# Layer-0 conv_in projection: gate evacuation moved from VectorE to ScalarE, with ScalarE's rounding loop unrolled to twelve tiles

A Trainium2 kernel in raw Bass, reviewed for correctness before it was run.

## The reference

~~~python
import jax, jax.numpy as jnp
from jax import lax
import numpy as np
D_MODEL = 1024
BATCH = 1
SEQ = 256
DEPTH = 2
N_MIXERS = 2
N_CONV_LAYERS = (DEPTH + 1) // 2
N_POOL_LAYERS = DEPTH // 2
CONV_WIDTH = 3
POOL_WINDOWS = (2, 4, 8, 16)
N_POOL_GROUPS = len(POOL_WINDOWS)
POOL_GROUP_W = D_MODEL // N_POOL_GROUPS
N_KEYS = 128
N_EXPERTS = N_KEYS * N_KEYS
PEER_HEADS = 8
PEER_TOPK = 16
D_QUERY = 256
D_HALF = D_QUERY // 2
TOK_CHUNK = 128
N_MOD = 6
EPS = 1e-6
kernel_name = "hybrid_shortconv_pool_peer_adaln"
def rmsnorm(x, g):
    xf = x.astype(jnp.float32)
    y = xf * lax.rsqrt(jnp.mean(xf * xf, axis=-1, keepdims=True) + EPS)
    return (y * g.astype(jnp.float32)).astype(x.dtype)
def modulate(h, shift, scale):
    return h * (1.0 + scale[:, None, :]) + shift[:, None, :]
def short_conv_mixer(h, w_in, conv_w, w_out):
    S = h.shape[1]
    proj = h @ w_in
    b_gate, c_gate, u = jnp.split(proj, 3, axis=-1)
    v = c_gate * u
    vp = jnp.pad(v, ((0, 0), (CONV_WIDTH - 1, 0), (0, 0)))
    conv = conv_w[0] * vp[:, 0:S]
    for k in range(1, CONV_WIDTH):
        conv = conv + conv_w[k] * vp[:, k:k + S]
    return (b_gate * conv) @ w_out
def pool_mixer(h, w_in, w_grp, scale, w_out):
    B, S, D = h.shape
    u = (h @ w_in).reshape(B, S, N_POOL_GROUPS, POOL_GROUP_W)
    cs = jnp.cumsum(u.astype(jnp.float32), axis=1)
    t = jnp.arange(S)
    pooled = []
    for g, w in enumerate(POOL_WINDOWS):
        cg = cs[:, :, g]
        lag = jnp.pad(cg, ((0, 0), (w, 0), (0, 0)))[:, :S]
        cnt = jnp.minimum(t + 1, w).astype(jnp.float32)[None, :, None]
        pooled.append((cg - lag) / cnt)
    pooled = jnp.stack(pooled, axis=2).astype(u.dtype) - u
    z = jnp.einsum('bsgi,gio->bsgo', pooled, w_grp).reshape(B, S, D) * scale
    return z @ w_out
def peer_ffn(h, w_q, k1, k2, u_tab, v_tab):
    B, S, D = h.shape
    T = B * S
    ht = h.reshape(T, D)
    q = (ht @ w_q).reshape(T, PEER_HEADS, 2, D_HALF)
    s1 = jnp.einsum('thd,nd->thn', q[:, :, 0], k1)
    s2 = jnp.einsum('thd,nd->thn', q[:, :, 1], k2)
    v1, i1 = lax.top_k(s1, PEER_TOPK)
    v2, i2 = lax.top_k(s2, PEER_TOPK)
    cand = (v1[..., :, None] + v2[..., None, :]).reshape(T, PEER_HEADS, PEER_TOPK * PEER_TOPK)
    sc, flat = lax.top_k(cand, PEER_TOPK)
    e1 = jnp.take_along_axis(i1, flat // PEER_TOPK, axis=-1)
    e2 = jnp.take_along_axis(i2, flat % PEER_TOPK, axis=-1)
    idx = e1 * N_KEYS + e2
    gate = jax.nn.softmax(sc.astype(jnp.float32), axis=-1).astype(h.dtype)
    n_chunks = T // TOK_CHUNK
    def block(args):
        xc, ic, gc = args
        ug = u_tab[ic]
        act = jax.nn.gelu(jnp.einsum('td,thkd->thk', xc, ug), approximate=False)
        vg = v_tab[ic]
        return jnp.einsum('thk,thkd->td', gc * act, vg)
    out = lax.map(block, (ht.reshape(n_chunks, TOK_CHUNK, D),
                          idx.reshape(n_chunks, TOK_CHUNK, PEER_HEADS, PEER_TOPK),
                          gate.reshape(n_chunks, TOK_CHUNK, PEER_HEADS, PEER_TOPK)))
    return out.reshape(B, S, D)
def setup_inputs(seed: int = 0) -> dict:
    key = jax.random.key(seed)
    ks = jax.random.split(key, 20)
    D = D_MODEL
    nrm = lambda k, shape, s: jax.random.normal(k, shape, jnp.float32) * s
    inv = D ** -0.5
    return {
        "x": nrm(ks[0], (BATCH, SEQ, D), 1.0),
        "c": nrm(ks[1], (BATCH, D), 1.0),
        "norm1_g": 1.0 + nrm(ks[2], (DEPTH, D), 0.05),
        "norm2_g": 1.0 + nrm(ks[3], (DEPTH, D), 0.05),
        "w_mod": nrm(ks[4], (DEPTH, D, N_MOD * D), 0.5 * inv),
        "b_mod": nrm(ks[5], (DEPTH, N_MOD * D), 0.02),
        "conv_w_in": nrm(ks[6], (N_CONV_LAYERS, D, 3 * D), inv),
        "conv_w": nrm(ks[7], (N_CONV_LAYERS, CONV_WIDTH, D), CONV_WIDTH ** -0.5),
        "conv_w_out": nrm(ks[8], (N_CONV_LAYERS, D, D), inv),
        "pool_w_in": nrm(ks[9], (N_POOL_LAYERS, D, D), inv),
        "pool_w_grp": nrm(ks[10], (N_POOL_LAYERS, N_POOL_GROUPS, POOL_GROUP_W, POOL_GROUP_W), POOL_GROUP_W ** -0.5),
        "pool_scale": 1.0 + nrm(ks[11], (N_POOL_LAYERS, D), 0.1),
        "pool_w_out": nrm(ks[12], (N_POOL_LAYERS, D, D), inv),
        "peer_w_q": nrm(ks[13], (DEPTH, D, PEER_HEADS * D_QUERY), inv),
        "peer_k1": nrm(ks[14], (DEPTH, N_KEYS, D_HALF), D_HALF ** -0.5),
        "peer_k2": nrm(ks[15], (DEPTH, N_KEYS, D_HALF), D_HALF ** -0.5),
        "peer_u": nrm(ks[16], (DEPTH, N_EXPERTS, D), inv),
        "peer_v": nrm(ks[17], (DEPTH, N_EXPERTS, D), 0.5),
        "final_g": 1.0 + nrm(ks[18], (D,), 0.05),
    }
def reference(x, c, norm1_g, norm2_g, w_mod, b_mod, conv_w_in, conv_w, conv_w_out,
              pool_w_in, pool_w_grp, pool_scale, pool_w_out,
              peer_w_q, peer_k1, peer_k2, peer_u, peer_v, final_g):
    c_act = jax.nn.silu(c)
    for i in range(DEPTH):
        mod = c_act @ w_mod[i] + b_mod[i]
        sh1, sc1, g1, sh2, sc2, g2 = jnp.split(mod, N_MOD, axis=-1)
        h = modulate(rmsnorm(x, norm1_g[i]), sh1, sc1)
        j = i // N_MIXERS
        if i % N_MIXERS == 0:
            y = short_conv_mixer(h, conv_w_in[j], conv_w[j], conv_w_out[j])
        else:
            y = pool_mixer(h, pool_w_in[j], pool_w_grp[j], pool_scale[j], pool_w_out[j])
        x = x + g1[:, None, :] * y
        h = modulate(rmsnorm(x, norm2_g[i]), sh2, sc2)
        x = x + g2[:, None, :] * peer_ffn(h, peer_w_q[i], peer_k1[i], peer_k2[i], peer_u[i], peer_v[i])
    return rmsnorm(x, final_g)
_drawn_inputs = setup_inputs
def setup_inputs(seed=0):
    import zlib
    import numpy as np
    out = dict(_drawn_inputs(seed))
    spreads = {}
    factors = {}
    for name, (base, spread) in spreads.items():
        noise = np.random.default_rng([zlib.crc32(name.encode()), seed]).standard_normal(out[name].shape)
        drawn = base * np.exp(spread * noise) if base else spread * noise
        out[name] = __import__('jax').numpy.asarray(drawn.astype(out[name].dtype))
    for name, factor in factors.items():
        out[name] = (out[name] * factor).astype(out[name].dtype)
    return out
~~~

## The kernel before

This version passed the check below.

Parts that the change does not touch are left out, as marked.

~~~python
from contextlib import ExitStack
import concourse.bass as bass
from concourse import mybir
F32 = mybir.dt.float32
F32R = mybir.dt.float32r
BF16 = mybir.dt.bfloat16
U32 = mybir.dt.uint32
ALU = mybir.AluOpType
ACT = mybir.ActivationFunctionType
AX_X = mybir.AxisListType.X
P = 128
D = 1024
DC = D // P
T = 256
TC = T // P
LAYERS = 2
NEXT = 5
MODS = 6
HEADS = 8
KEYS = 128
TOPK = 16
HALF = KEYS // 2
EPS = 1e-6
RING = 4
AHEAD = 3
WINDOWS = (16, 8, 4, 2)
PAD = max(WINDOWS)
TAPS = 3
SET = 8
SETS = P // SET
PAIRS = SET // 2
TURN = 76
FIRST_SET = 80
BANKS = 4
FOLDS = BANKS + KEYS - FIRST_SET
PARTS = 3
CHUNK = 1024
CHUNKS = KEYS * P // CHUNK
WRING = 4
WTILES = 2
GROUPS = KEYS // WTILES
LOWEST = -3.0e38
C_C, C_N1, C_N2 = 0, 8, 24
C_BM = 40
C_CW = C_BM + LAYERS * MODS * DC
C_PS = C_CW + TAPS * DC
C_FG = C_PS + DC
C_IOTA = C_FG + DC
C_EYE = C_IOTA + P
C_CNT = C_EYE + P
SMALL = C_CNT + len(WINDOWS) * PAD
HEAD = [(1, 0, 1), (1, 1, 1), (1, 2, 2), (1, 4, 2), (1, 6, 2), (0, 0, 2), (0, 2, 2), (0, 4, 2), (0, 6, 1), (0, 7, 1)]
STREAM = [[("conv_in", 24), ("conv_out", 8), ("query", 16), ("up", KEYS), ("down", KEYS)],
# ... lines 54 to 72 left out
def program(nc, small, x_in, k_t, w_mod, conv_in, conv_out, query, up, down, pool_in, pool_group, pool_out,
            x_spill, out):
    AT, TILES = places()
# ... lines 76 to 80 left out
    with ExitStack() as ctx:
        def sb(name, shape, dt):
            return ctx.enter_context(nc.sbuf_tensor(name, shape, dt))
        def sem(name):
            return ctx.enter_context(nc.semaphore(name))
        A = sb("acts", [P, KEYS * T], F32)
# ... lines 87 to 107 left out
        table = [nc.dram_tensor(f"table{n}", (P * KEYS * P, 1), F32, kind="Internal").ap() for n in range(LAYERS)]
# ... lines 109 to 116 left out
        X = part(0, DC * T).rearrange("p (c t) -> p c t", c=DC)
# ... lines 118 to 133 left out
        Z = part(B0 + 2560, DC * T).rearrange("p (c t) -> p c t", c=DC)
        UP = part(B0 + 4864, DC * (PAD + T)).rearrange("p (c t) -> p c t", c=DC)
        W1 = part(B0 + 7168, 2 * (PAD + T)).rearrange("p (c t) -> p c t", c=2)
        W2 = part(B0 + 7936, 2 * (PAD + T)).rearrange("p (c t) -> p c t", c=2)
        WS = part(B0 + 8704, 2 * PAD).rearrange("p (c t) -> p c t", c=2)
        ROWS = TC * HEADS
        E = part(B0, TC * D).rearrange("p (tc n) -> p tc n", tc=TC)
        B1 = TURN * T
        Q = part(B1, 2 * HEADS * T).rearrange("p (n t) -> p n t", n=2 * HEADS)
        S = part(B1 + 4096, ROWS * 2 * KEYS)
        EQ = part(B1 + 8192, 2 * 2 * TOPK * TOPK)
        o = B1 + 9216
        SC = part(o, T)
        FL = part(o + 256, T).bitcast(U32)
        IDX = part(o + 512, 2 * T).bitcast(U32)
        AB = part(o + 1024, 4 * TOPK).bitcast(U32)
        EX = part(o + 1088, 2 * T)
        GT1 = part(o + 1600, P)
        PLACE = part(o + 1600 + P, TOPK)
        SUM = part(o + 1856, ROWS)
        RS = part(o + 1872, ROWS)
# ... lines 155 to 161 left out
        def psum(name, n):
            return ctx.enter_context(nc.psum_tensor(name, [P, n, 512], F32))
# ... lines 164 to 212 left out
        stored = sem("stored")
        def tile_row(s):
            return raw[:, s]
        def flat(t):
            return t[:].rearrange("p a b -> p (a b)")
        def side(m):
            return acc[:, m % 4] if m % 4 < 2 else ps[:, m % 4 - 2]
        def turned_back(c):
            b = (ps, acc)[c // 4]
            return b[:, c % 4 // 2, (c % 2) * T:(c % 2 + 1) * T]
        block = ctx.enter_context(nc.Block())
        @block.sync
        def _(sp):
# ... lines 226 to 228 left out
            def load(layer, name, j, s):
                n0 = AT[layer, name]
                static = isinstance(j, int)
                if not static or n0 + j >= RING:
                    sp.wait_ge(low_ready, j + (n0 - RING + 1))
                src = tiles_of[name, layer]
                src = src[j] if static else src[bass.ds(j, 1)].rearrange("a p n -> (a p) n")
                sp.dma_start(tile_row(s), src).then_inc(raw_full[s], 16)
            def load_mod(layer, m, k, t, slot):
                sp.wait_ge(mtile_used, t + 1)
                sp.dma_start(mtile[:, slot], w_mod[layer, k * P:(k + 1) * P, m * D:(m + 1) * D]
                             ).then_inc(mtile_in[slot], 16)
            for n, (m, k, ks) in enumerate(HEAD):
                if n == 2:
                    sp.dma_start(A[:, 0:DC * T], x_in).then_inc(x_in_s, 16)
                if n == len(HEAD) - 2:
                    load(0, "conv_in", 0, 0)
                sp.dma_start(mhead[:, m, k:k + ks],
                             w_mod[0, k * P:(k + ks) * P, m * D:(m + 1) * D].rearrange("(k p) n -> p k n", p=P)
# ... lines 248 to 251 left out
            for t in range(1, 32):
                if t < 24:
                    load(0, "conv_in", t, t % RING)
                elif t < 32:
                    load(0, "conv_out", t - 24, t % RING)
# ... lines 257 to 266 left out
            def run(layer, name, tiles, first=0):
                with sp.Fori(0, tiles // RING) as i:
                    for s in range(RING):
                        load(layer, name, i * RING + (first + s), s)
# ... lines 271 to 274 left out
            for layer in range(LAYERS):
# ... lines 276 to 291 left out
                if layer == 0:
                    for j in range(8):
                        load(0, "up", j, j % RING)
                        clear(0, (8 + j) * CHUNK)
                    with sp.Fori(0, CHUNKS // 2) as i:
                        for s in range(RING):
                            load(0, "up", i * RING + (8 + s), s)
# ... lines 299 to 311 left out
                else:
# ... lines 313 to 318 left out
                    for q in range(8):
                        if q >= RING:
                            load(0, "down", HALF + q, q % RING)
                        if q < NEXT:
                            sp.wait_ge(next_used, q + 1)
                            sp.dma_start(ntile[:, q], w_mod[1, 0:P, q * D:(q + 1) * D]).then_inc(next_in[q], 16)
                    with sp.Fori(0, DC - 1) as i:
                        for q in range(8):
                            load(0, "down", i * 8 + (HALF + 8 + q), q % RING)
# ... lines 328 to 335 left out
        def _(pool):
# ... lines 337 to 358 left out
            for layer in range(LAYERS):
# ... lines 360 to 363 left out
                for s in range(WRING):
                    if s == 1:
                        pool.wait_ge(product, AT[layer, "down"] + RING)
                    fetch(layer, 0, s, layer * GROUPS - WRING + s + 1 if layer else None)
                with pool.Fori(0, GROUPS // WRING - 1) as i:
                    for s in range(WRING):
                        fetch(layer, i + 1, s, i * WRING + (layer * GROUPS + s + 1))
        @block.scalar
        def _(act):
            act.sem_inc(evac_act, 2)
            act.sem_inc(evac_dve, 2)
            def round_tile(n, s):
                act.wait_ge(product, n + 1)
                nc.scalar.activation(flat(high[s]), tile_row(s), ACT.Copy).then_inc(high_ready, 1)
            def arrived(k, s):
                act.wait_ge(raw_full[s], k * 16)
            def ahead(i, n0, s):
                t = s + AHEAD
                arrived(i + (n0 // RING + t // RING + 1), t % RING)
                round_tile(i * RING + (n0 + t), t % RING)
            def second_half(i, n, bank_, to):
                act.wait_ge(product, i * RING + (n + 1 + RING))
                nc.scalar.activation(to, bank_[:, T:2 * T], ACT.Copy).then_inc(half_out, 1)
            def load_table(func):
                warm_count[0] += 1
# ... lines 389 to 393 left out
            def norm(k):
# ... lines 395 to 397 left out
                        square(c)
                elif k % 2:
                    act.dma_start(x_spill, flat2(X)).then_inc(spilled, 16)
                act.wait_ge(stat_done, k + 1)
                nc.scalar.activation(sd, gp[:, 0, 0:TC], ACT.Sqrt, bias=eps[:, 0:1],
                                     scale=1.0 / D).then_inc(sd_done, 1)
                if k == 4:
                    return
                if k == 0:
                    for n in range(AHEAD):
                        arrived(1, n)
                        nc.scalar.activation(flat(high[n]), tile_row(n), ACT.Copy).then_inc(high_ready, 1)
                shift = mod[:, (3 * (k % 2)) * DC:(3 * (k % 2) + 1) * DC]
                act.wait_ge(mod_taken, (2, 5, 7, 8)[k])
                for c in range(DC):
                    act.wait_ge(xr_done, DC * k + c + 1)
                    nc.scalar.activation(mov_h[:, c], xr[:, c], ACT.Identity,
                                         bias=shift[:, c:c + 1]).then_inc(mh_done, 1)
            def flat2(v):
                return v.rearrange("p c t -> p (c t)")
            def split_z(free, ready):
                for c in range(DC):
                    act.wait_ge(*free(c))
                    act.wait_ge(*ready(c))
                    nc.scalar.activation(mov_h[:, c], Z[:, c], ACT.Copy).then_inc(mh_done, 1)
            def only_round(n0, tiles):
                with act.Fori(0, tiles // RING) as i:
                    for s in range(RING):
                        ahead(i, n0, s)
            def round_and_square(n0, evac0):
                for c in range(DC + 1):
                    if c < DC:
                        ahead(c // RING, n0, c % RING)
                    if c:
                        act.wait_ge(evac_dve, 2 + evac0 + c)
                        nc.scalar.activation(sq[:, c - 1], X[:, c - 1], ACT.Square).then_inc(sq_done, 1)
            act.dma_start(keys, k_t[0]).then_inc(keys_in, 16)
            act.wait_ge(small_in, 16)
            nc.scalar.activation(ctmp[:], sm[:, C_C:C_C + DC], ACT.Exp, scale=-1.0).then_inc(cexp, 1)
            act.wait_ge(const_ready, 2)
            load_table(ACT.Sqrt)
            for layer in range(LAYERS):
                norm_k = 2 * layer
                norm(norm_k)
                if layer == 0:
                    only_round(AT[0, "conv_in"], 24)
                    split_z(lambda c: (freed, c + 1), lambda c: (evac_dve, 2 + 3 * (c + 1)))
                    round_and_square(AT[0, "conv_out"], 24)
                else:
                    n0 = AT[1, "pool_in"]
                    for j in range(8):
                        ahead(j // RING, n0, j % RING)
                        act.wait_ge(product, n0 + j + 1 + RING)
                        nc.scalar.activation(UP[:, j, PAD:PAD + T], ps[:, j % 2, 0:T], ACT.Copy).then_inc(evac_dve, 1)
                    split_z(lambda c: (product, AT[1, "pool_group"] + RING), lambda c: (z_ready, c + 1))
                    n0 = AT[1, "pool_group"]
                    for j in range(4):
                        ahead(0, n0, j)
                        act.wait_ge(product, n0 + j + 1 + RING)
                        for c in range(2 * j, 2 * j + 2):
                            nc.scalar.activation(mov_h[:, c], ps[:, j % 2, (c % 2) * T:(c % 2 + 1) * T], ACT.Copy,
                                                 scale=sm[:, C_PS + c:C_PS + c + 1]).then_inc(mh_done, 1)
                    round_and_square(AT[1, "pool_out"], 44)
                norm(norm_k + 1)
                n0 = AT[layer, "query"]
                load_table(ACT.Gelu)
                for s in range(RING):
                    ahead(0, n0, s)
                    if s < 2:
                        act.wait_ge(product, n0 + s + 1 + RING)
                        nc.scalar.activation(A[:, B1 + s * T:B1 + (s + 1) * T], ps[:, s, 0:T], ACT.Copy
                                             ).then_inc(evac_act, 1)
                    else:
                        second_half(0, n0 + s, ps[:, s % 2], A[:, B1 + s * T:B1 + (s + 1) * T])
                with act.Fori(0, 16 // RING - 1) as i:
                    for s in range(RING):
                        ahead(i, n0 + RING, s)
                        second_half(i, n0 + RING + s, ps[:, s % 2],
                                    A[:, bass.ds(i * (RING * T) + (B1 + (RING + s) * T), T)])
                act.wait_ge(evac_act, 2 + layer * (16 + KEYS) + 16)
                act.wait_ge(spilled, 16 * (layer + 1))
                n0 = AT[layer, "up"]
                def gelu(i, first, s):
                    ahead(i, n0 + first, s)
                    act.wait_ge(product, i * RING + (n0 + first + s + 1 + RING))
                    nc.scalar.activation(A[:, bass.ds(i * (RING * T) + (first + s) * T, T)],
                                         ps[:, s % 2, 0:T], ACT.Gelu).then_inc(evac_act, 1)
                def gelus(first, trips):
                    with act.Fori(0, trips) as i:
                        for s in range(RING):
                            gelu(i, first, s)
                for n in range(8):
                    gelu(0, n - n % RING, n % RING)
                    act.wait_ge(score_done, 8 * layer + n + 1)
                    if n == 0:
                        act.wait_ge(gate2_used, DC * (layer + 1))
                    nc.scalar.activation(S[:, n * 512:(n + 1) * 512], gp[:, n % 2, :], ACT.Copy
                                         ).then_inc(score_out, 1)
                exps = {(HEADS + 1) * p + 11: p for p in range(HEADS)}
# ... lines 497 to 514 left out
                trips = (KEYS - FIRST_SET) // RING - 2
                with act.Fori(0, trips) as i:
                    for s in range(RING):
                        ahead(i, n0 + FIRST_SET + RING, s)
# ... lines 519 to 524 left out
                def weight(g, s, group):
                    act.wait_ge(weighed, group + (layer * GROUPS + 1))
                    nc.scalar.activation(mov_h[:, s], A[:, bass.ds(g * T, T)] if not isinstance(g, int)
                                         else A[:, g * T:(g + 1) * T], ACT.Copy).then_inc(wh_ready, 1)
                for j in range(KEYS - RING, KEYS):
                    if j == KEYS - 1:
# ... lines 531 to 539 left out
                for j in range(KEYS - RING, KEYS):
                    last_gelu(j)
                n0 = AT[layer, "down"]
                for half in range(2):
                    first = half * HALF
                    act.wait_ge(weighted, (2 * layer + half + 1) * SETS)
                    for s in range(2 if half == 0 else 0, AHEAD):
                        if half == 0:
                            act.wait_ge(block_left, layer * RING + s + 1)
                        else:
                            act.wait_ge(product, n0 + first + s + 1)
                        weight(first + s, s, (first + s) // WTILES)
                    with act.Fori(0, HALF // RING - 1) as i:
                        for s in range(RING):
                            ahead(i, n0 + first, s)
                            weight(i * RING + (first + s + AHEAD), (s + AHEAD) % RING, i * (RING // WTILES) + (first + s + AHEAD) // WTILES)
                    last = n0 + first + HALF - RING
                    if half == 1:
# ... lines 558 to 563 left out
                def evac(b):
                    act.wait_ge(acc_done, 3 * layer + b + 1)
                    nc.scalar.activation(E[:, b % 2, (b // 2) * 512:(b // 2 + 1) * 512], acc[:, b, :], ACT.Copy
                                         ).then_inc(acc_out_act, 1)
                def squares(c0):
# ... lines 569 to 582 left out
        def _(dve):
# ... lines 584 to 587 left out
            def rest_of(n):
                if n < TILES:
                    dve.wait_ge(high_ready, n + 1)
                    nc.vector.tensor_tensor(flat(low[n % RING]), tile_row(n % RING),
                                            flat(high[n % RING]).bitcast(F32), ALU.subtract).then_inc(low_ready, 1)
            def slot(n):
                rest_of(n + AHEAD)
            dve.wait_ge(cexp, 1)
            link(nc.vector.tensor_scalar(ctmp[:], ctmp[:], 1.0, None, ALU.add))
# ... lines 597 to 624 left out
            def norm(k, shift_last=None):
# ... lines 626 to 646 left out
                if k == 2:
                    rest_of(AT[1, "pool_in"] + 1)
                dve.wait_ge(spread_done, k + 1)
                if k < 4:
# ... lines 651 to 676 left out
            def split_z(c0=0, c1=DC):
                for c in range(c0, c1):
                    moved[0] += 1
                    dve.wait_ge(mh_done, moved[0])
                    nc.vector.tensor_tensor(mov_l[:, c], Z[:, c], mov_h[:, c].bitcast(F32),
                                            ALU.subtract).then_inc(ml_done, 1)
            def bank(n0, j):
                slot(n0 + j)
                dve.wait_ge(product, n0 + j + 1 + RING)
                return ps[:, j % 2, 0:T]
            def use_mtile(m, k, t, slot_):
                dve.wait_ge(mtile_in[slot_], t)
                add_mod(m, mtile[:, slot_], k, False).then_inc(mtile_used, 1)
            def residual(n0, layer):
# ... lines 691 to 697 left out
                for c in range(DC):
                    slot(n0 + c)
                    if layer == 0:
                        dve.wait_ge(shift2_in[c % 2], (c // 2 + 1) * 16)
# ... lines 702 to 706 left out
                    if layer == 0 and c in (0, 4):
                        finish_mod(0, (2,) if c == 0 else (4,))
                    dve.wait_ge(product, n0 + c + 1 + RING)
                    nc.vector.scalar_tensor_tensor(X[:, c], ps[:, c % 2, 0:T], mod[:, 2 * DC + c:2 * DC + c + 1],
                                                   X[:, c], ALU.mult, ALU.add).then_inc(evac_dve, 1)
            def retrieval(layer, n0):
                tile = [0]
                def beside():
                    slot(n0 + tile[0])
                    tile[0] += 1
                def four(p):
# ... lines 718 to 867 left out
                    return v.unsqueeze(2).broadcast_to([P, PAIRS, n, 2])
                def number(a, b):
                    return iota[:, a:b].unsqueeze(1).broadcast_to([P, PAIRS, b - a, 2])
                eq = hot1[:, u, :, PARTS - 1]
                same = did(nc.vector.tensor_tensor(eq, number(half * HALF, (half + 1) * HALF), over(idx1, HALF),
                                                   ALU.is_equal))
                nc.vector.tensor_tensor(hot2[:, u], number(0, P), over(idx2, P), ALU.is_equal)
                need(same)
                parts = gate[:, k * PAIRS:(k + 1) * PAIRS].rearrange("p h n two -> p (h n) two")
                nc.vector.tensor_tensor(
                    hot1[:, u].rearrange("p h n e two -> p (h n) e two"),
                    eq.unsqueeze(2).broadcast_to([P, PAIRS, PARTS, HALF, 2]).rearrange("p h n e two -> p h n (e two)"),
                    parts.unsqueeze(2).broadcast_to([P, PAIRS * PARTS, HALF, 2]), ALU.mult).then_inc(hot1_ready, 1)
            def weigh(layer, half, k):
                u = k % 2
                dve.wait_ge(scattered, (2 * layer + half) * SETS + k + 1)
                a = A[:, half * B0:half * B0 + HALF * T].rearrange("p (g t) -> p g t", t=T)
                a = a[:, :, P + k * SET:P + (k + 1) * SET]
                g = gp[:, u, :].rearrange("p (t g) -> p g t", t=SET)
                nc.vector.tensor_tensor(a, a, g, ALU.mult).then_inc(weighted, 1)
            def weigh_first(layer, q):
                dve.wait_ge(wt_in[q % WRING], 16 * (layer * (GROUPS // WRING) + q // WRING + 1))
                a = A[:, WTILES * q * T:WTILES * (q + 1) * T].rearrange("p (g t) -> p g t", t=T)[:, :, 0:P]
                nc.vector.tensor_tensor(a, a, wt[q % WRING].rearrange("p (g t) -> p g t", t=P),
                                        ALU.mult).then_inc(weighed, 1)
            halves = [0]
            def fold(bank_, at):
                halves[0] += 1
                dve.wait_ge(half_out, halves[0])
                return nc.vector.tensor_tensor(A[:, at:at + T], bank_[:, 0:T], A[:, at:at + T], ALU.add)
            def two_sets(half, k):
                for n in range(2):
                    weigh(layer, half, k + n)
                for n in range(2, 4):
                    if k + n < SETS:
                        hots(half, k + n)
            for layer in range(LAYERS):
                if layer == 0:
                    norm(0, lambda: finish_mod(0, (0,)))
                    n0 = AT[0, "conv_in"]
                    link(nc.vector.memset(vp, 0.0))
                    dve.wait_ge(const_ready, 4)
                    for j in range(DC):
                        q = j % 2
                        w = [sm[:, C_CW + k * DC + j:C_CW + k * DC + j + 1] for k in range(TAPS)]
                        p = bank(n0, 3 * j)
                        nc.vector.tensor_copy(cs[:, q], p).then_inc(evac_dve, 1)
                        use_mtile(2, j, (j + 1) * 16, 0)
                        p = bank(n0, 3 * j + 1)
                        dve.wait_ge(evac_dve, 2 + 3 * j + 1)
                        nc.vector.tensor_tensor(vp[:, q, 2:2 + T], p, cs[:, q], ALU.mult).then_inc(evac_dve, 1)
                        dve.wait_ge(evac_dve, 2 + 3 * j + 2)
                        link(nc.vector.tensor_scalar(cv[:, 0], vp[:, q, 0:T], w[0], None, ALU.mult))
                        link(nc.vector.scalar_tensor_tensor(cv[:, 1], vp[:, q, 1:1 + T], w[1], cv[:, 0],
                                                            ALU.mult, ALU.add))
                        three = did(nc.vector.scalar_tensor_tensor(cv[:, 2], vp[:, q, 2:2 + T], w[2], cv[:, 1],
                                                                   ALU.mult, ALU.add))
                        slot(n0 + 3 * j + 2)
                        if j == DC - 1:
                            split_z(0, DC - 1)
                        dve.wait_ge(product, n0 + 3 * j + 3 + RING)
                        need(three)
                        nc.vector.tensor_tensor(Z[:, j], ps[:, (3 * j + 2) % 2, 0:T], cv[:, 2],
                                                ALU.mult).then_inc(evac_dve, 1)
                        if j == DC - 1:
                            split_z(DC - 1)
                        use_mtile(4, j, (j + 1) * 16, 1)
                        dve.wait_ge(mtile_used, 2 + 2 * j + 2)
                    residual(AT[0, "conv_out"], 0)
                    norm(1)
                else:
                    norm(2)
                    n0 = AT[1, "pool_in"]
                    link(nc.vector.memset(UP[:, :, 0:PAD], 0.0))
                    for g, w in enumerate(WINDOWS):
                        for j in (2 * g, 2 * g + 1):
                            slot(n0 + j)
                        dve.wait_ge(evac_dve, 2 + 32 + 2 * g + 2)
                        src, span, spare = UP[:, 2 * g:2 * g + 2], 1, [W1, W2]
                        end = PAD + T
                        while span < w:
                            dst = spare[0]
                            lo = 2 * span - 1
                            link(nc.vector.tensor_tensor(dst[:, :, lo:end], src[:, :, lo:end],
                                                         src[:, :, lo - span:end - span], ALU.add))
                            src, span, spare = dst, 2 * span, spare[::-1]
                        u = UP[:, 2 * g:2 * g + 2]
                        z = Z[:, 2 * g:2 * g + 2]
                        counts = sm[:, C_CNT + g * PAD:C_CNT + (g + 1) * PAD].unsqueeze(1).broadcast_to([P, 2, PAD])
                        link(nc.vector.tensor_tensor(WS, src[:, :, PAD:2 * PAD], counts, ALU.mult))
                        link(nc.vector.scalar_tensor_tensor(z, src[:, :, PAD:end], 1.0 / w, u[:, :, PAD:end],
                                                            ALU.mult, ALU.subtract))
# ... lines 960 to 962 left out
                    finish_mod(1, (2, 3))
                    n0 = AT[1, "pool_group"]
                    for j in range(4):
                        slot(n0 + j)
                        moved[0] += 2
                        dve.wait_ge(mh_done, moved[0])
                        for c in range(2 * j, 2 * j + 2):
                            nc.vector.scalar_tensor_tensor(
                                mov_l[:, c], ps[:, j % 2, (c % 2) * T:(c % 2 + 1) * T], sm[:, C_PS + c:C_PS + c + 1],
                                mov_h[:, c].bitcast(F32), ALU.mult, ALU.subtract).then_inc(ml_done, 1)
                        dve.wait_ge(ml_done, moved[0])
                        dve.sem_inc(evac_dve, 1)
                    finish_mod(1, (4,))
                    residual(AT[1, "pool_out"], 1)
                    norm(3)
                for j in range(16):
                    if j == 2:
                        dve.wait_ge(evac_act, 2 + layer * (16 + KEYS) + 2)
                    slot(AT[layer, "query"] + j)
                    if j >= 2:
                        fold(ps[:, j % 2], B1 + j * T).then_inc(evac_act, 1)
                    if j % 2:
                        k = j // 2
# ... lines 986 to 989 left out
                def low_weight(g):
                    if g < KEYS:
                        s = g % RING
                        dve.wait_ge(wh_ready, g + (layer * KEYS + 1))
                        nc.vector.tensor_tensor(mov_l[:, s], A[:, g * T:(g + 1) * T], mov_h[:, s].bitcast(F32),
                                                ALU.subtract).then_inc(wl_ready, 1)
                n0 = AT[layer, "up"]
                retrieval(layer, n0)
                hots(0, 0)
# ... lines 999 to 1001 left out
                for j in range(FIRST_SET, KEYS):
                    if j == KEYS - 1:
                        weigh_first(layer, 0)
                        for g in range(2):
                            low_weight(g)
                    slot(n0 + j)
                    fold(side(j - FIRST_SET), j * T).then_inc(folded, 1)
                    place = (j - FIRST_SET) % 6
# ... lines 1010 to 1015 left out
                    elif place == 0 and 0 < k < SETS:
                        hots(0, k + 1)
                n0 = AT[layer, "down"]
                weigh_first(layer, 1)
                low_weight(2)
# ... lines 1021 to 1023 left out
                for j in range(HALF):
                    slot(n0 + j)
                    if j + AHEAD < HALF:
                        low_weight(j + AHEAD)
                    if j + 2 < GROUPS:
                        weigh_first(layer, j + 2)
                    if j % 8 == (2 if j >= 8 else 3):
                        two_sets(1, j // 8 * 2)
                for g in range(AHEAD):
                    low_weight(HALF + g)
                for j in range(HALF - AHEAD):
                    slot(n0 + HALF + j)
                    low_weight(HALF + j + AHEAD)
                    i, q = j // 8, j % 8
                    if layer == 0 and q < NEXT:
# ... lines 1039 to 1056 left out
                for c in range(1, DC // 2):
# ... lines 1058 to 1060 left out
                    nc.vector.tensor_tensor(total, sq[:, 0] if c == 1 else total, sq[:, c],
                                            ALU.add).then_inc(half_done, 1)
                dve.wait_ge(product, n0 + KEYS + RING)
                evac(3)
                add_to_x(DC // 2)
                slot(n0 + KEYS - 3)
                dve.wait_ge(x_ready, DC * (layer + 1))
            norm(4)
        @block.tensor
        def _(pe):
            pe.sem_inc(product, RING)
            pe.wait_ge(const_ready, 3)
            sums = [0]
# ... lines 1074 to 1111 left out
            def first_two(layer, name, evac, evac0):
                late = name == "conv_in"
                pe.wait_ge(low_ready, AT[layer, name] + (1 if late else 2))
                pe.wait_ge(evac, evac0 + 2)
                def one(s, w, m, c, first, last):
                    return nc.tensor.matmul(ps[:, s, 0:T], w[s][:, c], m[:, c], start=first, stop=last)
                for c in range(DC):
                    pe.wait_ge(mh_done, moved[0] * DC + c + 1)
                    for s in range(2):
                        one(s, high, mov_h, c, c == 0, False)
                        if s == 0 or not late:
                            one(s, low, mov_h, c, False, False)
                if late:
                    pe.wait_ge(low_ready, AT[layer, name] + 2)
                    for c in range(DC):
                        one(1, low, mov_h, c, False, False)
                lag = DC // 2
                for c in range(DC + lag):
                    if c < DC:
                        moving(c)
                        ins = one(0, high, mov_l, c, False, c == DC - 1)
                        if c == DC - 1:
                            ins.then_inc(product, 1)
                    if c >= lag:
                        ins = one(1, high, mov_l, c - lag, False, c - lag == DC - 1)
                ins.then_inc(product, 1)
            def three(dst, s, c, mv, first, last, skip=False):
                for n, (w, m) in enumerate(((high, mov_h), (high, mov_l), (low, mov_h))):
                    ins = nc.tensor.matmul(dst, w[s][:, c], m[:, mv], start=(first and n == 0),
                                           stop=(last and n == 2), skip_group_check=skip)
# ... lines 1142 to 1159 left out
            def project(layer, name, i, s, evac, evac0, last=False):
                pe.wait_ge(low_ready, i * RING + (AT[layer, name] + s + 1))
                pe.wait_ge(evac, i * RING + (evac0 + s + 1))
                for c in range(0 if name == "query" else DC):
# ... lines 1164 to 1173 left out
                else:
                    ins.then_inc(product, 1)
            def run(layer, name, tiles, evac, evac0, behind_norm=False):
                if behind_norm:
# ... lines 1178 to 1189 left out
            for layer in range(LAYERS):
# ... lines 1191 to 1218 left out
                else:
# ... lines 1220 to 1222 left out
                    for s in range(RING):
                        pe.wait_ge(low_ready, AT[1, "pool_group"] + s + 1)
                        pe.wait_ge(evac_dve, 40 + s + 1)
                        for oc in range(2):
                            for kc in range(2):
                                pe.wait_ge(ml_done, moved[0] * DC + 2 * s + kc + 1)
                                ins = three(ps[:, s % 2, oc * T:(oc + 1) * T], s, 2 * oc + kc, 2 * s + kc,
                                            kc == 0, kc == 1)
                        ins.then_inc(product, 1)
                    moved[0] += 1
                    sum_mod((4,))
# ... lines 1234 to 1240 left out
                def up_tile(i, first, s, per=RING):
                    pe.wait_ge(low_ready, i * per + (n0 + first + s + 1))
                    pe.wait_ge(evac_act, i * per + (out_act + 16 + first + s + 1))
                    for c in range(DC):
                        ins = three(ps[:, s % 2, 0:T], s % RING, c, c, c == 0, c == DC - 1)
                    ins.then_inc(product, 1)
                def scores(n):
                    if n == 0:
# ... lines 1249 to 1287 left out
                def late_tile(i, s, freeing=False):
                    pe.wait_ge(low_ready, i * 12 + (n0 + FIRST_SET + s + 1))
                    pe.wait_ge(folded, i * 12 + (layer * FOLDS + s + 1))
                    side_by_side(side(s), s % RING, freeing).then_inc(product, 1)
                    if s % 6 == 3:
                        scatter(0, i, s // 6 * 2, 4)
# ... lines 1294 to 1304 left out
                for half in range(2):
                    def down_banks(s, banks, closing, opening=False):
# ... lines 1307 to 1315 left out
                        return ins
                    def arrived(i, s, per=RING):
                        pe.wait_ge(low_ready, i * per + (n0 + half * HALF + s + 1))
                        pe.wait_ge(wl_ready, i * per + (layer * KEYS + half * HALF + s + 1))
                    def down_tile(i, s, per=RING, opening=False):
                        arrived(i, s, per)
                        down_banks(s % RING, range(4), False, opening).then_inc(product, 1)
                    if half == 0:
                        for s in range(8):
# ... lines 1325 to 1363 left out
                for s in range(RING):
                    down_banks(s, (2, 3), s == RING - 1).then_inc(product, 1)
                    if s == 0:
                        turn_back(0)
# ... lines 1368 to 1376 left out
def kernel(**inputs):
# ... lines 1378 to 1415 left out
    for name, v in arrays.items():
        arrays[name] = v = np.ascontiguousarray(v)
        args.append(nc.dram_tensor(name, v.shape, mybir.dt.from_np(v.dtype), kind="ExternalInput").ap())
    x_spill = nc.dram_tensor("x_spill", (P, DC * T), F32, kind="Internal").ap()
    out = nc.dram_tensor("out", (P, DC * T), F32, kind="ExternalOutput").ap()
# ... lines 1421 to 1425 left out
~~~

## The change

In the short convolution's input projection, VectorE evacuates all three tiles of each channel chunk and also splits weights and accumulates the modulation. The change moves the plain PSUM-to-`cs` copy of every third tile to ScalarE, which already walks the same tiles to round weights. ScalarE's loop becomes two trips of twelve tiles, so buffer and bank indices stay static. The copy still signals `evac_dve`, so the PE's bank handshake and VectorE's wait before the multiply keep their numbers.

~~~diff
--- before.py
+++ after.py
@@ -439,9 +439,20 @@
             for layer in range(LAYERS):
                 norm_k = 2 * layer
                 norm(norm_k)
                 if layer == 0:
-                    only_round(AT[0, "conv_in"], 24)
+                    n0 = AT[0, "conv_in"]
+                    with act.Fori(0, 2) as i:
+                        for s in range(12):
+                            t = s + AHEAD
+                            arrived(i * 3 + (n0 // RING + t // RING + 1), t % RING)
+                            act.wait_ge(product, i * 12 + (n0 + t + 1))
+                            nc.scalar.activation(flat(high[t % RING]), tile_row(t % RING), ACT.Copy
+                                                 ).then_inc(high_ready, 1)
+                            if s % 3 == 0:
+                                act.wait_ge(product, i * 12 + (n0 + s + 1 + RING))
+                                nc.scalar.activation(cs[:, s // 3 % 2], ps[:, s % 2, 0:T], ACT.Copy
+                                                     ).then_inc(evac_dve, 1)
                     split_z(lambda c: (freed, c + 1), lambda c: (evac_dve, 2 + 3 * (c + 1)))
                     round_and_square(AT[0, "conv_out"], 24)
                 else:
                     n0 = AT[1, "pool_in"]
@@ -909,10 +920,9 @@
                     dve.wait_ge(const_ready, 4)
                     for j in range(DC):
                         q = j % 2
                         w = [sm[:, C_CW + k * DC + j:C_CW + k * DC + j + 1] for k in range(TAPS)]
-                        p = bank(n0, 3 * j)
-                        nc.vector.tensor_copy(cs[:, q], p).then_inc(evac_dve, 1)
+                        slot(n0 + 3 * j)
                         use_mtile(2, j, (j + 1) * 16, 0)
                         p = bank(n0, 3 * j + 1)
                         dve.wait_ge(evac_dve, 2 + 3 * j + 1)
                         nc.vector.tensor_tensor(vp[:, q, 2:2 + T], p, cs[:, q], ALU.mult).then_inc(evac_dve, 1)
~~~

## The check

The check is the build for the chip, then a run in the instruction-level simulator with its race detector on. The run must end, and the outputs must be finite and agree with the reference within bounds. The ways it can end:

A. it passes
B. a data race: two accesses to the same memory (SBUF, PSUM or DRAM) that nothing orders, a PSUM bank conflict among them
C. a semaphore race: a wait that different increments can meet, or an increment or clear that is not ordered with a wait and can change what the wait sees
D. deadlock or hang: instructions wait on each other for ever, whether the build finds the cycle, the simulator stops, or the run times out
E. NaN or inf turns up in an output or on the way
F. wrong values: finite, but they differ from the reference by more than the check allows
G. a read of memory that was never written or still holds another tile's data, or an access out of bounds
H. the build refuses the kernel: no space, an operand or instruction that the hardware rules do not allow, or a check of the builder such as low-precision accumulation
I. the chip stops the program with an error

## The review, before the run

**`evac_dve` now has two producers (highest risk).** Tile n uses bank `ps[:, n % 2]`. `project` admits it with `pe.wait_ge(evac, i * RING + (evac0 + s + 1))`, that is `evac_dve >= n + 1`, with 2 pre-credited. The intended meaning is that tiles 0..n-2 are evacuated. A bare count means this only if evacuations complete in tile order. When VectorE did all three per chunk, its program order gave that.

Now tile 3j comes from ScalarE and tiles 3j+1 and 3j+2 from VectorE. The question is whether ScalarE's copy of tile 3j+3 can precede VectorE's `Z[:, j]` read of tile 3j+2.

- PE may run tile 3j+3 once `evac_dve >= 3j+4`, which means tiles 0..3j+1. Its low weights come from `slot(n0 + 3*j)`. Neither involves the `Z` multiply.
- ScalarE's copy waits only on `product` for tile 3j+3 and on `raw_full`, whose load depends on an older `low_ready`. Neither involves `Z`.
- With 0..3j+1 counted, the semaphore stands at 3j+4. The next increment can be VectorE's `Z` (tile 3j+2) or ScalarE's copy (tile 3j+3).
- PE's wait for tile 3j+4 is `evac_dve >= 3j+5`, so either increment meets it. That tile writes bank (3j+4)%2, the same bank `Z` reads as `ps[:, (3 * j + 2) % 2, 0:T]`.

The first case is j=0. Tiles 0 and 1 bring the count to 4, and PE tile 4 waits for 5. Tile 3's copy can supply it while tile 2 is unread. This recurs for j=0..6.

The order is not remote in time either. After the `vp` multiply frees tile 3j+3's bank, VectorE still has three chained convolution operations and a 1024-column subtraction in `slot(n0 + 3*j + 2)` before `Z`. PE needs 24 matmuls of 256 columns and ScalarE one short copy. Those spans are comparable.

**Other waits on `evac_dve`.** VectorE's `2 + 3*j + 1` is exact, because tile 3j+3 cannot finish before the `vp` increment of tile 3j+1. Its `2 + 3*j + 2` is exact for the same reason. PE's waits for tiles 3j+3 and 3j+5 are exact. ScalarE's `split_z` wait for c=6 (23) could be met by the copy of tile 21 instead of `Z[:, 6]`. The `freed` wait covers it, since tile 23 needs 24, which implies `Z[:, 6]`.

**`cs` reuse.** Chunk j+2 overwrites `cs[:, q]` after product 3j+6. That product needs `evac_dve >= 3j+7`, well past the `vp` multiply of chunk j. Safe. The read after write is covered by VectorE's wait at 2+3j+1.

**Loop arithmetic.** Two trips of 12 tiles give 24 `high_ready` increments, as before. The arrival count `i * 3 + t // RING + 1` and the product wait `i * 12 + n0 + t + 1` match `ahead`. Twelve is a multiple of 2, 3 and 4, so bank, slot and `cs` parity repeat each trip. Increments on `evac_dve` stay at 24.

**Deadlock.** After rounding tile s+3, ScalarE waits for product s. PE needs only already rounded weights for it, and VectorE's `slot(3j)` needs tile 3j+3, which is rounded first. No cycle is visible.

**Operands and numerics.** This is an fp32 PSUM-to-SBUF Copy on ScalarE, which may read PSUM, and the values are unchanged. VectorE's multiply has one PSUM input.

**Smaller doubt.** VectorE waited for `const_ready` 4 before its old copy, and ScalarE has no such explicit wait before writing `cs`. The reason for that wait is in a part not shown.

**Least trusted place.** It is the `.then_inc(evac_dve, 1)` on ScalarE's copy, read against PE's wait for tile 3j+4. The semaphore ambiguity permits a PSUM overwrite; a semaphore check should speak first.

Chances: A 0.11, B 0.21, C 0.60, D 0.02, E 0.01, F 0.03, G 0.01, H 0.01, I 0.00.
Forecast: C

## The result

The version failed with a semaphore race.

~~~text
SemaphoreRace: Activation (I-1921) increments semaphore 107:evac_dve from 5 to 6 and is not ordered after PE (I-8820)'s wait for it >= 5, which can be met by DVE (I-4259) (incremented it to 5) and also by this update: on hardware the wait may pass after either.
~~~

## The repair

A later version passed the same check. Against the failing version:

~~~diff
--- before.py
+++ after.py
@@ -443,18 +443,19 @@
                     n0 = AT[0, "conv_in"]
                     with act.Fori(0, 2) as i:
                         for s in range(12):
                             t = s + AHEAD
                             arrived(i * 3 + (n0 // RING + t // RING + 1), t % RING)
                             act.wait_ge(product, i * 12 + (n0 + t + 1))
                             nc.scalar.activation(flat(high[t % RING]), tile_row(t % RING), ACT.Copy
                                                  ).then_inc(high_ready, 1)
                             if s % 3 == 0:
+                                act.wait_ge(evac_dve, i * 12 + (2 + s))
                                 act.wait_ge(product, i * 12 + (n0 + s + 1 + RING))
                                 nc.scalar.activation(cs[:, s // 3 % 2], ps[:, s % 2, 0:T], ACT.Copy
                                                      ).then_inc(evac_dve, 1)
                     split_z(lambda c: (freed, c + 1), lambda c: (evac_dve, 2 + 3 * (c + 1)))
                     round_and_square(AT[0, "conv_out"], 24)
                 else:
                     n0 = AT[1, "pool_in"]
                     for j in range(8):
                         ahead(j // RING, n0, j % RING)
~~~

## Why

**Where the count stands.** ScalarE credits the semaphore with `act.sem_inc(evac_dve, 2)`. After the change, each chunk j adds three increments from two engines. ScalarE's `cs` copy counts tile 3j, VectorE's `vp` multiply counts tile 3j+1, and VectorE's `Z[:, j]` multiply counts tile 3j+2.

In the simulated order the first increments are:

- tile 0, ScalarE: 2 to 3
- tile 1, VectorE: 3 to 4
- tile 2, VectorE: 4 to 5
- tile 3, ScalarE: 5 to 6

The last two are the updates in the message: DVE "incremented it to 5", and Activation goes "from 5 to 6".

**The wait they compete for.** After the first two tiles, PE admits a tile with `pe.wait_ge(evac, i * RING + (evac0 + s + 1))`. With `evac0` at 0, tile n waits for n+1, so the wait for 5 belongs to tile 4. The `run` call that passes `evac0` is among the omitted lines, but VectorE's own waits, `2 + 3 * j + 1` and so on, fit the same numbering. Tile 4 writes bank 0 of `ps`, where `Z[:, 0]` reads tile 2. The wait is meant to say that tiles 0 to 2 have been evacuated.

**Why two updates can meet it.** At count 4, tiles 0 and 1 have been evacuated.

- VectorE can supply 5 once it has run its convolution chain, `slot(n0 + 3 * j + 2)` and the `Z` multiply.
- ScalarE can supply 5 as soon as tile 3's product exists. Tile 3 needs `evac_dve >= 4`, which already holds. Before its copy ScalarE waits for `raw_full` and for `product`, which say that weights have landed and matmuls have finished. Neither says that `Z[:, 0]` has read its bank.

Nothing therefore orders tile 3's increment after PE's wait for 5, which is the message. The same gap exists for each tile 3j+3 against PE's wait for tile 3j+4, with j from 0 to 6. In the version before, VectorE issued all three evacuations of a chunk, and its program order made the count equal to the tile order.

**The repair.** One line is added before the copy: `act.wait_ge(evac_dve, i * 12 + (2 + s))`. Over the eight copies it waits for 2, 5, 8, 11, then 14, 17, 20, 23, which is 2+3j for tile 3j. For tile 3 it waits for 5, and at that point only `Z[:, 0]` can have supplied the fifth count. ScalarE's update is then always 5 to 6 and cannot be the one that lets tile 4 through.

The other direction was already closed. VectorE's `dve.wait_ge(evac_dve, 2 + 3 * j + 1)` makes tile 3j+1 count after tile 3j. All 24 increments now fall in tile order.

This cures the fault rather than hiding it. The bank-0 read of tile 2 now precedes the count that admits tile 4, so the PSUM overwrite is excluded along with the ambiguity.

**What was not at fault.** The difference between the failing version and the one that passed is that one line. The twelve-tile unrolling, the `arrived` arithmetic, the `cs` parity, the move of the copy to ScalarE, and the lack of a `const_ready` wait there all remain in the version that passed.

**What stays open.** The reported run met the wait in the harmless order. It does not show how often, or whether, ScalarE would overtake VectorE in time. A separate semaphore for ScalarE's copies, with every wait on the count split to match, could be another way to remove the ambiguity; it was not run.

## On a chip

It could do harm: if tile 3's copy counts before `Z[:, 0]` has read tile 2, PE may write tile 4 into the same bank, so `Z[:, 0]` would read overwritten values or the two accesses would collide. This rests on the code's bank indices, on the tool's words "on hardware the wait may pass after either", and on the Trainium skill's page on PSUM, which says that a TensorE write meeting a VectorE read in one bank and quadrant raises an error and returns wrong data. Whether the timing on a chip would ever produce that order is not shown.

## The review in hindsight

The review forecast C and named the pair the tool reported. The deciding step was to treat `evac_dve` as a bare count and ask which update could be the next one at 4: "The next increment can be VectorE's `Z` (tile 3j+2) or ScalarE's copy (tile 3j+3)." It had also listed what ScalarE's copy waits for and found nothing that depends on `Z`. It also reached the right letter.

Two supports were thinner than they read. "Those spans are comparable" is an estimate that no run tested, and in the reported run VectorE's update came first. The argument did not need it, because the checker asks for order and not for time. The claim that `freed` covers the `split_z` wait depends on where `freed` is incremented, which the printed lines do not include. The arithmetic after that point does hold, as a count of 24 cannot be reached without `Z[:, 6]`.

## What to carry to other kernels

When one evacuation in a sequence moves to another engine and keeps incrementing the old semaphore, the count may no longer tell which tile was evacuated. For each wait value, list every increment that could be the one to reach it; if two engines can and the wait does not need both increments, the wait is ambiguous, and one cure is to add a wait that forces the increments into tile order. Check both directions, because here VectorE already waited for ScalarE while ScalarE did not wait for VectorE's `Z` read. Correct totals and a harmless order in the simulated run do not clear such a wait.
